# A change to a kernel

A Trainium2 kernel in Tile for eight cores. Each change is traced through the code before it is run; then its result is given, and at the end why.

## The inputs

From the reference program:

~~~python
D_MODEL = 1024
BATCH = 1
SEQ = 1024
DEPTH = 1
MEM_LEN = 256
N_MLSTM_HEADS = 4
MLSTM_HEAD_DIM = 128
MLSTM_WIDTH = N_MLSTM_HEADS * MLSTM_HEAD_DIM
CONV_WIDTH = 4
MLSTM_CHUNK = 128
N_DIFF_HEADS = 4
DIFF_QK_DIM = 64
DIFF_V_DIM = 2 * DIFF_QK_DIM
DIFF_WIDTH = N_DIFF_HEADS * DIFF_V_DIM
Q_BLOCK = 128
N_MEM_HEADS = 4
MEM_HEAD_DIM = 128
MEM_WIDTH = N_MEM_HEADS * MEM_HEAD_DIM
MIX_WIDTH = MLSTM_WIDTH + DIFF_WIDTH + MEM_WIDTH
IN_WIDTHS = (MLSTM_WIDTH, MLSTM_WIDTH, MLSTM_WIDTH,
             2 * N_DIFF_HEADS * DIFF_QK_DIM, 2 * N_DIFF_HEADS * DIFF_QK_DIM, DIFF_WIDTH, DIFF_WIDTH,
             MEM_WIDTH, MEM_WIDTH)
IN_WIDTH = 4608
NORM_EPS = 1e-6
kernel_name = 'hybrid_mlstm_diffattn_memxattn'
_first_inputs = setup_float32
_narrow_inputs = setup_float32
~~~

The reference program's inputs, by name, type and shape, before any split over the cores:

~~~text
x: bfloat16 [1, 1024, 1024]
mem: bfloat16 [1, 256, 1024]
norm_g: bfloat16 [1, 1024]
w_in: bfloat16 [1, 1024, 4608]
conv_w: bfloat16 [1, 4, 512]
conv_b: bfloat16 [1, 512]
wq_m: bfloat16 [1, 4, 128, 128]
wk_m: bfloat16 [1, 4, 128, 128]
wv_m: bfloat16 [1, 4, 128, 128]
w_if: bfloat16 [1, 1536, 8]
b_if: bfloat16 [1, 8]
mnorm_g: bfloat16 [1, 512]
skip_m: bfloat16 [1, 512]
lam_q1: bfloat16 [1, 64]
lam_k1: bfloat16 [1, 64]
lam_q2: bfloat16 [1, 64]
lam_k2: bfloat16 [1, 64]
dnorm_g: bfloat16 [1, 512]
mem_norm_g: bfloat16 [1, 1024]
w_mem_kv: bfloat16 [1, 1024, 1024]
w_out: bfloat16 [1, 1536, 1024]
final_g: bfloat16 [1024]
~~~

## The kernel

This version passes the check below.

~~~python
from collections import deque
from concourse import mybir, bass
from concourse.libnrt import PhysicalAddress, get_dma_mask_from_physical, logical_to_physical_core_id
from concourse.masks import make_identity
BF = mybir.dt.bfloat16
F32 = mybir.dt.float32
ALU = mybir.AluOpType
ACTF = mybir.ActivationFunctionType
AX = mybir.AxisListType
ENG = mybir.EngineType
GROUPS = [list(range(8))]
NEG = -1.0e30
EPS = 1e-6
HF = (slice(0, 512), slice(512, 1024))
QT = tuple(slice(i * 256, (i + 1) * 256) for i in range(4))
def input_shard_spec():
    return {"x": (None, ("core_a", "core_b", "hbm"), None)}
def bc(ap, shape):
    return ap.to_broadcast(shape)
class Ctx:
    pass
class Banks:
    def __init__(self, nc, ps, wsb, hT, bufs):
        self.bufs = bufs
        self.nc, self.ps, self.wsb, self.hT, self.q = nc, ps, wsb, hT, deque()
    def bank(self, name, shape=(128, 512), dt=F32):
        return self.ps.tile(list(shape), dt, name=name, tag="b", bufs=self.bufs)
    def add(self, cost, fn):
        self.q.append((cost, fn))
    def fill(self, t):
        while self.q and t > 0:
            cost, fn = self.q.popleft()
            fn()
            t -= cost
    def projB(self, i, evac, name):
        for hf in range(2):
            box = []
            def step(k, hf=hf, box=box):
                if k == 0:
                    box.append(self.bank("%s%d" % (name, hf)))
                    self.last = box[0]
                self.nc.tensor.matmul(box[0][:], self.wsb[:, i, k], self.hT[:, k, HF[hf]], start=(k == 0), stop=(k == 7))
            for k in range(8):
                self.add(0.263, lambda k=k, step=step: step(k))
            self.add(0, lambda hf=hf, box=box: evac(hf, box[0]))
    def projA(self, i, evac, name):
        for g in range(2):
            box = []
            def step(c, k, g=g, box=box):
                if not box:
                    box.append(self.bank("%s%d" % (name, g), (128, 4, 128)))
                t0 = (4 * g + c) * 128
                self.nc.tensor.matmul(box[0][:, c], self.hT[:, k, t0:t0 + 128], self.wsb[:, i, k],
                                      start=(k == 0), stop=(k == 7))
            for c in range(4):
                for k in range(8):
                    self.add(0.066, lambda c=c, k=k, step=step: step(c, k))
            self.add(0, lambda g=g, box=box: evac(g, box[0]))
    def silu2(self, i, th, z, name):
        def evac(h, p):
            self.nc.scalar.activation(out=th[:, HF[h]], in_=p[:], func=ACTF.Tanh, scale=0.5)
            self.nc.vector.scalar_tensor_tensor(out=z[:, HF[h]], in0=th[:, HF[h]], scalar=1.0, in1=p[:],
                                                op0=ALU.add, op1=ALU.mult)
        self.projB(i, evac, name)
def out_x(nc, g, qs=range(4)):
    if g.po:
        pass
    elif g.wide:
        g.po = [g.wide.tile([128, 512], F32, name="pos%d" % i, tag="po", bufs=4)[:, 0:QT[i].stop - QT[i].start] for i in range(4)]
    else:
        g.po = [g.B.bank("po%d" % i, (128, QT[i].stop - QT[i].start))[:] for i in range(4)]
    for i in qs:
        nc.tensor.matmul(g.po[i], g.ident[:], g.xs[:, QT[i]], start=True, stop=False)
def out_mm(nc, g, src, r0, w0, rs=range(4), qs=range(4)):
    for r in rs:
        for i in qs:
            nc.tensor.matmul(g.po[i], src[:, r0 + r], g.w_out_sb[:, w0 + r, QT[i]], start=False, stop=False)
def out_final(nc, g, src, r0, w0):
    po, fgb, junk, yo = g.po, g.fgb, g.junk, g.yo
    for i in range(4):
        for r in range(4):
            nc.tensor.matmul(po[i], src[:, r0 + r], g.w_out_sb[:, w0 + r, QT[i]], start=False, stop=(r == 3))
    ss2, pf = g.ss2, g.pf
    for i in range(4):
        nc.scalar.activation(out=junk[:, QT[i]], in_=po[i], func=ACTF.Square, accum_out=ss2[:, i:i + 1])
        if i < 3:
            nc.vector.tensor_scalar(ss2[:, 4 + i:5 + i], ss2[:, i:i + 1], 1.0 / 1024, ss2[:, 3 + i:4 + i] if i else EPS, ALU.mult, ALU.add)
        nc.vector.tensor_tensor(out=pf[:, QT[i]], in0=po[i], in1=fgb[:, QT[i]], op=ALU.mult)
    nc.scalar.activation(out=ss2[:, 7:8], in_=ss2[:, 3:4], func=ACTF.Abs_reciprocal_sqrt, scale=1.0 / 1024, bias=ss2[:, 6:7])
    nc.scalar.activation(out=yo[:, 0:448], in_=pf[:, 0:448], func=ACTF.Copy, scale=ss2[:, 7:8])
    for t in (slice(448, 768), slice(768, 1024)):
        nc.vector.tensor_scalar(yo[:, t], pf[:, t], ss2[:, 7:8], None, ALU.mult)
def collect(tc, g):
    cc, yy, yo = g.cc, g.yy, g.yo
    for arm in tc.SwitchCoreId([ENG.Pool], n=128):
        rank = arm.logical % 8
        phys = lambda r: logical_to_physical_core_id(arm.logical - rank + r, arm.node_id_4, trn_type="TRN2")
        d = phys(0)
        pa = PhysicalAddress.from_phys(d)
        if rank != 0:
            cc.remote_dma(yy[:, rank], yo[:], remote_sem=cc.sems[7 + rank], pid=pa.pnc, routing_id=pa.rid,
                          dma_engine_mask=get_dma_mask_from_physical(arm.pa.phys, d))
        else:
            cc.wait_entry_barrier(synchronizes=[yy[:]])
            for r in range(1, 8):
                n = bin(get_dma_mask_from_physical(phys(r), d)).count("1")
                cc.wait_inc(cc.sems[7 + r], n, acquire=[yy[:, r]])
def first_proj(nc, g, hook):
    cc, hT4, p0 = g.cc, g.hT4, g.p0
    for c in range(4):
        cc.wait_inc(cc.sems[c], g.inc, acquire=[hT4[:, 2 * c:2 * c + 2]])
    xp = [g.B.bank("p0_ps%d" % hf) for hf in range(2)]
    for k, hf in [(k, hf) for k in range(6) for hf in range(2)] + [(6, 0), (7, 0), (6, 1), (7, 1)]:
        if k == 4 and hf == 0:
            hook()
        nc.tensor.matmul(xp[hf][:], g.wsb[:, 0, k], g.hT[:, k, HF[hf]], start=(k == 0), stop=(k == 7))
    nc.scalar.copy(p0[:, 4:516], xp[0][:])
    nc.scalar.copy(p0[:, 516:1028], xp[1][:])
def mem_setup(nc, g):
    mss, mem, mn, memT, gT_, prmT, B, junk, ident = g.mss, g.mem, g.mn, g.memT, g.gT_, g.prmT, g.B, g.junk, g.ident
    for a in range(2):
        nc.scalar.activation(out=junk[:], in_=mem[:, a], func=ACTF.Square, accum_out=mss[:, a:a + 1])
    nc.vector.memset(g.wg[:], 0.0)
    nc.vector.memset(g.p0[:, 0:4], 0.0)
    nc.vector.tensor_copy(g.brow[:], bc(g.identf[0:8, 7:8], [8, 512]))
    nc.vector.tensor_scalar(mss[:, 0:2], mss[:, 0:2], 1.0 / 1024, EPS, ALU.mult, ALU.add)
    nc.scalar.activation(out=mss[:, 4:6], in_=mss[:, 0:2], func=ACTF.Abs_reciprocal_sqrt)
    nc.scalar.activation(out=g.warm[:, 0:1], in_=g.warm[:, 1:2], func=ACTF.Silu)
    for a in range(2):
        nc.vector.tensor_scalar(mn[a][:], mem[:, a], mss[:, 4 + a:5 + a], None, ALU.mult)
    mps = []
    for a in range(2):
        mp = B.bank("mp%d" % a, (128, 8, 128), BF)
        mps.append(mp)
        for k in range(8):
            nc.tensor.transpose(mp[:, k], mn[a][:, k * 128:(k + 1) * 128], ident[:])
    def prm_setup():
        pt_ps = B.bank("prmT", (128, 8), BF)
        nc.tensor.transpose(pt_ps[:], g.prm[:], ident[0:8, 0:8])
        nc.scalar.copy(prmT[:], pt_ps[:])
        for j in range(4):
            nc.vector.tensor_scalar(g.diagw[:, j], ident[:], prmT[:, j:j + 1], None, ALU.mult)
        nc.vector.tensor_scalar(g.mgh[:], prmT[:, 4:6], 0.5, None, ALU.mult)
    for a in range(2):
        nc.vector.tensor_tensor(out=memT[:, :, a * 128:(a + 1) * 128], in0=mps[a][:],
                                in1=bc(gT_[:, 8:16].unsqueeze(2), [128, 8, 128]), op=ALU.mult)
    g.warm_pe(2, B.bank("wpm"))
    return prm_setup
def kernel(tc, ins, outs):
    nc = tc.nc
    out = outs[0]
    pid = nc.partition_id()
    SYNC_DEP = mybir.DependencyInfo(mybir.DependencyClass.Sync, mybir.DependencyReason.DATA)
    def rows(ap, k):
        return ap.rearrange("(k p) c -> p k c", p=128)
    g = Ctx()
    with tc.sbuf_pool(name="pool", bufs=1) as pool:
        def sb(shape, dt, name):
            return pool.tile(shape, dt, name=name)
        xs = sb([128, 1024], BF, "xs")
        nc.sync.dma_start(out=xs[:], in_=ins["x"][0])
        mem = sb([128, 2, 1024], BF, "mem")
        nc.sync.dma_start(out=mem[:], in_=ins["mem"][0].rearrange("(a p) d -> p a d", p=128))
        prg = sb([16, 128], BF, "prg")
        nc.scalar.dma_start(out=prg[0:8, :], in_=ins["norm_g"][0].rearrange("(k p) -> k p", p=128))
        nc.scalar.dma_start(out=prg[8:16, :], in_=ins["mem_norm_g"][0].rearrange("(k p) -> k p", p=128))
        prm = sb([8, 128], BF, "prm")
        nc.vector.memset(prm[:], 0.0)
        role = pid // 4
        head = pid % 4
        hcol = head * 128
        wsb = sb([128, 5, 8, 128], BF, "wsb")
        w_in = ins["w_in"][0]
        def load_w(i):
            if i == 3:
                off = hcol + (1 - role) * 512 + 3072
            elif i == 4:
                off = hcol + 4096
            else:
                off = hcol + role * 1536 + 512 * i
            return nc.sync.dma_start(out=wsb[:, i], in_=rows(w_in[:, bass.ds(off, 128)], 8))
        load_w(0)
        load_w(1)
        nc.sync.dma_start(out=prm[0:4, :], in_=ins["conv_w"][0][:, bass.ds(hcol, 128)])
        for r, n in ((4, "mnorm_g"), (5, "skip_m"), (6, "dnorm_g"), (7, "conv_b")):
            nc.sync.dma_start(out=prm[r:r + 1, :], in_=ins[n][:, bass.ds(hcol, 128)])
        wm = sb([128, 3, 128], BF, "wm")
        wif = sb([128, 3, 8], BF, "wif")
        warm = sb([128, 2], F32, "warm")
        nc.vector.memset(warm[:], 1.0)
        nc.scalar.activation(out=warm[:, 0:1], in_=warm[:, 1:2], func=ACTF.Abs_reciprocal_sqrt)
        ident = sb([128, 128], BF, "ident")
        make_identity(nc, ident[:])
        identf = sb([128, 128], F32, "identf")
        nc.gpsimd.tensor_copy(identf[:], ident[:])
        maskT = sb([128, 128], BF, "maskT")
        nc.vector.memset(maskT[:], 0.0)
        nc.gpsimd.affine_select(out=maskT[:], in_=maskT[:], compare_op=ALU.is_ge, fill=NEG, base=0,
                                pattern=[[1, 128]], channel_multiplier=-1)
        junk = sb([128, 1024], F32, "junk")
        ssa = sb([128, 4], F32, "ssa")
        xn = sb([128, 1024], BF, "xn")
        gT_ = sb([128, 16], F32, "gT_")
        mine = sb([128, 8, 128], BF, "mine")
        hT = sb([128, 8, 1024], BF, "hT")
        hT4 = hT[:].rearrange("p k (r t) -> p k r t", t=128)
        prmT = sb([128, 8], F32, "prmT_sb")
        mss = sb([128, 6], F32, "mss")
        memT = sb([128, 8, 256], BF, "memT")
        mn = [sb([128, 1024], BF, "mn%d" % a) for a in range(2)]
        wT = sb([128, 3, 128], BF, "wT")
        wg = sb([128, 2, 16], BF, "wg")
        diagw = sb([128, 4, 128], BF, "diagw")
        brow = sb([8, 512], BF, "brow")
        mgh = sb([128, 2], F32, "mgh")
        p0 = sb([128, 1028], BF, "p0")
        recv = sb([128, 8, 16], F32, "recv")
        ycall = sb([128, 8, 128], BF, "ycall")
        half = (slice(0, 64), slice(64, 128))
        w_out_sb = sb([128, 12, 1024], BF, "w_out_sb")
        fgb = sb([128, 1024], BF, "fgb")
        yT = sb([128, 8, 128], BF, "yT")
        ymall = sb([128, 8, 128], BF, "ymall")
        ydall = [sb([128, 8, 128], BF, "ydall%d" % w) for w in range(2)]
        yc = sb([128, 4, 128], BF, "yc")
        zall = sb([128, 8, 128], BF, "zall")
        ym = sb([128, 4, 128], BF, "ym")
        yo = sb([128, 1024], BF, "yo")
        ss2 = sb([128, 8], F32, "ss2")
        pf = sb([128, 1024], F32, "pf")
        yy = sb([128, 8, 1024], BF, "yy")
        with tc.collective(replica_groups=GROUPS, shared_outs=[hT[:], recv[:], ycall[:], ymall[:], ydall[0][:], ydall[1][:], zall[:], yy[:]], sems=17) as cc:
            g.cc = cc
            with tc.psum_pool(name="ps", bufs=1) as ps, tc.manual_schedule(engines={ENG.PE, ENG.Activation, ENG.DVE}):
                B = Banks(nc, ps, wsb, hT, 6)
                nc.scalar.activation(out=junk[:, 0:512], in_=xs[:, 0:512], func=ACTF.Square, accum_out=ssa[:, 0:1])
                nc.vector.scalar_tensor_tensor(out=junk[:, 512:], in0=xs[:, 512:], scalar=1.0, in1=xs[:, 512:],
                                               op0=ALU.mult, op1=ALU.mult, accum_out=ssa[:, 1:2])
                nc.vector.tensor_scalar(ssa[:, 1:2], ssa[:, 1:2], 1.0 / 1024, EPS, ALU.mult, ALU.add)
                nc.scalar.activation(out=ssa[:, 3:4], in_=ssa[:, 0:1], func=ACTF.Abs_reciprocal_sqrt, scale=1.0 / 1024,
                                     bias=ssa[:, 1:2])
                wps = B.bank("wps")
                def warm_pe(n, wps):
                    for _ in range(n):
                        nc.tensor.matmul(wps[:], ident[:], xs[:, 0:512], start=True, stop=True)
                for hf in range(2):
                    nc.vector.tensor_scalar(xn[:, HF[hf]], xs[:, HF[hf]], ssa[:, 3:4], None, ALU.mult)
                warm_pe(3, wps)
                pg_ps = B.bank("pg_ps", (128, 16), BF)
                nc.tensor.transpose(pg_ps[:], prg[:], ident[0:16, 0:16])
                nc.scalar.copy(gT_[:], pg_ps[:])
                xT = []
                for c in range(4):
                    p = B.bank("xT%d" % c, (128, 2, 128), BF)
                    for k in range(2):
                        nc.tensor.transpose(p[:, k], xn[:, (2 * c + k) * 128:(2 * c + k + 1) * 128], ident[:])
                    xT.append(p)
                warm_pe(5, wps)
                if True:
                    for c in range(4):
                        sl = slice(2 * c, 2 * c + 2)
                        nc.vector.tensor_tensor(out=mine[:, sl], in0=xT[c][:],
                                                in1=bc(gT_[:, sl].unsqueeze(2), [128, 2, 128]), op=ALU.mult)
                        inc = cc.remote_dma_broadcast_einops(hT4[:, sl], mine[:, sl], remote_sem=cc.sems[c],
                                                             repeat="R p k f -> S p k R f")
                    trig0 = cc.triggers[0]
            def after_bcast(dma):
                tc.add_manual_dep(dma.ins, trig0.ins.name, SYNC_DEP, reason="queue behind gather")
                return dma
            def load_tail(trig):
                ds = [nc.sync.dma_start(out=w_out_sb[:, 4 * i:4 * i + 4], in_=rows(ins["w_out"][0][i * 512:(i + 1) * 512, :], 4))
                      for i in (2, 0, 1)]
                ds.append(nc.sync.dma_start(out=fgb[:], in_=ins["final_g"][:].unsqueeze(0).to_broadcast([128, 1024])))
                for d in ds:
                    tc.add_manual_dep(d.ins, trig.ins.name, SYNC_DEP, reason="queue order")
            for n, v in list(locals().items()):
                setattr(g, n, v)
            def send_y(dst, src, sem):
                cc.remote_dma_broadcast_einops(dst[:], src[:], remote_sem=cc.sems[sem], rearrange="R f S t -> S f R t")
            def mul_yc():
                cc.wait_inc(cc.sems[5], 16, acquire=[ycall[:]])
                nc.vector.tensor_tensor(out=yc[:], in0=ycall[:, 0:4], in1=ycall[:, 4:8], op=ALU.mult)
            def wait_y():
                cc.wait_inc(cc.sems[7], 8, acquire=[ymall[:, 0:4]])
                cc.wait_inc(cc.sems[15], 8, acquire=[zall[:, 0:4]])
                nc.vector.tensor_tensor(out=ym[:], in0=ymall[:, 0:4], in1=zall[:, 0:4], op=ALU.mult)
            def wait_yd(w):
                cc.wait_inc(cc.sems[(6, 16)[w]], 8, acquire=[ydall[w][:, 4:8]])
            g.wait_yd = wait_yd
            def send_z(z):
                cc.remote_dma_broadcast_einops(zall[:], z[:].rearrange("p (c t) -> p c t", t=128), remote_sem=cc.sems[15],
                                               rearrange="R f S t -> S f R t")
            g.send_z = send_z
            g.po = g.wide = None
            g.send_y, g.wait_y, g.mul_yc = send_y, wait_y, mul_yc
            with tc.If(pid < 4) as cmp:
                with tc.sbuf_pool(name="mpool", bufs=1) as ap, tc.psum_pool(name="mps", bufs=1) as g.ps:
                    g.B = Banks(nc, g.ps, wsb, hT, 8)
                    mlstm_arm(tc, nc, ins, g, ap)
                collect(tc, g)
            g.po = None
            with cmp.Else():
                with tc.sbuf_pool(name="dpool", bufs=1) as ap, tc.psum_pool(name="dps", bufs=1) as g.ps:
                    g.B = Banks(nc, g.ps, wsb, hT, 4)
                    diff_arm(tc, nc, ins, g, ap)
                collect(tc, g)
        with tc.If(pid == 0):
            nc.scalar.dma_start(out=out[0, 0:128, :], in_=yo[:])
            for r in (1, 2, 3, 4, 5, 6, 7):
                eng = nc.sync if r % 2 else nc.scalar
                eng.dma_start(out=out[0, r * 128:(r + 1) * 128, :], in_=yy[:, r])
def mlstm_arm(tc, nc, ins, g, pool):
    cc = g.cc
    sb = lambda shape, dt, name: pool.tile(shape, dt, name=name)
    ident, identf, maskT, wm, wg, memT, mgh = g.ident, g.identf, g.maskT, g.wm, g.wg, g.memT, g.mgh
    recv, yT, ycall, hT, xm = g.recv, g.yT, g.ycall, g.hT, g.p0
    SC = 128.0 ** -0.5
    B = g.B
    bank, add, fill, mm = B.bank, B.add, B.fill, nc.tensor.matmul
    bsel = sb([128, 8], BF, "bsel")
    nc.sync.dma_start(out=bsel[:], in_=ins["b_if"][:, :].to_broadcast([128, 8]))
    for j, n in enumerate(("wq_m", "wk_m", "wv_m")):
        g.after_bcast(nc.sync.dma_start(out=wm[:, j], in_=ins[n][0][bass.ds(g.head, 1), :, :].rearrange("o d e -> d (o e)")))
    g.after_bcast(nc.sync.dma_start(out=g.wif[:], in_=ins["w_if"][0].rearrange("(j c) g -> c j g", c=512)[bass.ds(g.hcol, 128)]))
    g.after_bcast(g.load_w(3))
    g.after_bcast(g.load_w(2))
    wkv = sb([128, 2, 8, 128], BF, "wkv")
    for j in range(2):
        g.after_bcast(nc.sync.dma_start(out=wkv[:, j], in_=g.rows(ins["w_mem_kv"][0][:, bass.ds(g.hcol + 512 * j, 128)], 8)))
    onesf = sb([128, 128], F32, "onesf")
    nc.gpsimd.memset(onesf[:], 1.0)
    zf = sb([128, 128], F32, "zf")
    nc.gpsimd.memset(zf[:], 0.0)
    tri = sb([128, 128], F32, "tri")
    nc.gpsimd.affine_select(out=tri[:], in_=onesf[:], compare_op=ALU.is_ge, fill=0.0, base=0,
                            pattern=[[1, 128]], channel_multiplier=-1)
    u2 = sb([40, 128], BF, "u2")
    nc.gpsimd.memset(u2[:], 0.0)
    nG = sb([8, 128], F32, "nG")
    nG2 = sb([40, 128], BF, "nG2")
    nc.gpsimd.memset(nG2[:], 0.0)
    selc = sb([40, 8, 128], BF, "selc")
    nM2 = sb([40, 128], BF, "nM2")
    nc.gpsimd.memset(selc[:], 0.0)
    nc.gpsimd.memset(nM2[:], 0.0)
    for r0 in (0, 32):
        nc.gpsimd.tensor_copy(selc[r0:r0 + 8], bc(identf[r0:r0 + 8, r0:r0 + 8].unsqueeze(2), [8, 8, 128]))
    bsend = sb([128, 8, 2], F32, "bsend")
    nc.gpsimd.memset(bsend[:], 0.0)
    nc.gpsimd.tensor_scalar(bsend[:, 0:4], bsel[:].rearrange("p (a s) -> p s a", a=2), 0.25, 1.0, ALU.mult, ALU.mult)
    xcv = sb([128, 1024], BF, "xcv")
    gsb = sb([128, 8, 16], F32, "gsb")
    kn = sb([128, 8, 128], BF, "kn")
    va = sb([128, 8, 129], BF, "va")
    nc.gpsimd.memset(va[:, :, 128:129], 1.0)
    qT = sb([128, 1024], BF, "qT")
    kT = sb([128, 1024], BF, "kT")
    tho = sb([128, 8, 128], BF, "tho")
    sx = sb([128, 1024], BF, "sx")
    thz, zm = (sb([128, 1024], BF, n) for n in ("thz", "zm"))
    qcT = sb([128, 1024], BF, "qcT")
    kmT = sb([128, 256], BF, "kmT")
    vm = sb([128, 2, 129], BF, "vm")
    nc.gpsimd.memset(vm[:, :, 128:129], 1.0)
    mxn = sb([128, 8], F32, "mxn")
    pn = sb([128, 8, 256], BF, "pn")
    pT = sb([128, 2, 1024], BF, "pT")
    ocn = sb([128, 8, 128], BF, "ocn")
    rdc = sb([128, 8], F32, "rdc")
    ycT = sb([128, 8, 128], BF, "ycT")
    warm2 = sb([128, 1], F32, "warm2")
    mhalf = sb([128, 4], F32, "mhalf")
    nc.gpsimd.memset(mhalf[:], -0.5)
    def q_rows(lhs, rhs, evac, name):
        for h in range(2):
            def go(h=h):
                p = bank("%s%d" % (name, h), (128, 4, 128))
                for c in range(4):
                    mm(p[:, c], lhs(4 * h + c), rhs(4 * h + c), start=True, stop=True)
                evac(h, p)
            add(0.27, go)
    def q_cols(w, src, evac, name):
        for hf in range(2):
            def go(hf=hf):
                p = bank("%s%d" % (name, hf))
                mm(p[:], w, src[:, HF[hf]], start=True, stop=True)
                evac(hf, p)
            add(0.263, go)
    def act_copy(dst, scale=1.0):
        return lambda h, p: nc.scalar.activation(out=dst(h), in_=p[:], func=ACTF.Copy, scale=scale)
    def dve_copy(dst, scale=1.0):
        return lambda h, p: nc.vector.tensor_scalar(dst(h), p[:], scale, None, ALU.mult)
    with tc.manual_schedule(engines={ENG.PE, ENG.Activation, ENG.DVE, ENG.Pool}):
        prm_setup = mem_setup(nc, g)
        first_proj(nc, g, prm_setup)
        wT_ps = bank("wT_ps", (128, 3, 128), BF)
        cv = []
        for hf in range(2):
            p = bank("cv%d" % hf)
            cv.append(p)
            mm(p[:], g.prm[:], g.brow[:], start=True, stop=False)
            for j in range(4):
                mm(p[:], g.diagw[:, j], xm[:, 1 + j + hf * 512:1 + j + hf * 512 + 512], start=False, stop=(j == 3))
            if hf == 0:
                for j in range(3):
                    nc.tensor.transpose(wT_ps[:, j], wm[:, j], ident[:])
                nc.vector.tensor_copy(g.wT[:], wT_ps[:])
        B.projA(1, lambda h, p: nc.scalar.activation(out=tho[:, 4 * h:4 * h + 4], in_=p[:], func=ACTF.Tanh, scale=0.5), "om_ps")
        wg_ps = bank("wg_ps", (128, 2, 8))
        mm(wg_ps[:, 0], g.wT[:, 0], g.wif[:, 0], start=True, stop=False)
        mm(wg_ps[:, 0], g.wT[:, 1], g.wif[:, 1], start=False, stop=True)
        mm(wg_ps[:, 1], g.wT[:, 2], g.wif[:, 2], start=True, stop=True)
        for hf in range(2):
            nc.scalar.activation(out=xcv[:, HF[hf]], in_=cv[hf][:], func=ACTF.Silu)
            if hf == 0:
                nc.scalar.copy(wg[:, :, 0:8].rearrange("p j (s a) -> p j a s", a=2), wg_ps[:].rearrange("p j (a s) -> p j a s", a=2))
        fill(0.5)
        gp = bank("gp", (128, 8, 16))
        for c in range(8):
            if c == 4:
                fill(0.3)
            mm(gp[:, c], xm[:, 4 + c * 128:132 + c * 128], wg[:, 1], start=True, stop=False)
            mm(gp[:, c], xcv[:, c * 128:(c + 1) * 128], wg[:, 0], start=False, stop=True)
        nc.vector.tensor_tensor(out=gsb[:].rearrange("p s (c a) -> p c s a", a=2), in0=gp[:].rearrange("p c (s a) -> p c s a", a=2),
                                in1=bc(bsend[:].unsqueeze(1), [128, 8, 8, 2]), op=ALU.add)
        cc.remote_dma_broadcast_einops(recv[:], gsb[:], remote_sem=cc.sems[4], rearrange="R p S f -> S p R f")
        g.load_tail(cc.triggers[-1])
        nc.gpsimd.tensor_scalar(sx[:], xcv[:], mgh[:, 1:2], 1.0, ALU.mult, ALU.mult)
        om_rest = list(B.q)
        B.q.clear()
        q_rows(lambda c: xm[:, 4 + c * 128:132 + c * 128], lambda c: wm[:, 2], dve_copy(lambda h: va[:, 4 * h:4 * h + 4, 0:128]), "v_ps")
        nc.scalar.activation(out=warm2[:], in_=onesf[:, 0:1], func=ACTF.Softplus)
        q_rows(lambda c: xcv[:, c * 128:(c + 1) * 128], lambda c: wm[:, 1], act_copy(lambda h: kn[:, 4 * h:4 * h + 4], SC), "k_ps")
        kTp, qTp = {}, {}
        q_cols(wm[:, 0], xcv, lambda h, p: qTp.__setitem__(h, p), "q_ps")
        q_cols(wm[:, 1], xcv, lambda h, p: kTp.__setitem__(h, p), "kT_ps")
        qcopy = lambda h: nc.scalar.activation(out=qT[:, HF[h]], in_=qTp[h][:], func=ACTF.Copy)
        fill(100)
        km_ps = bank("km_ps", (128, 256))
        for k in range(8):
            mm(km_ps[:], wkv[:, 0, k], memT[:, k], start=(k == 0), stop=(k == 7))
        B.q.extend(om_rest)
        B.projB(3, act_copy(lambda h: qcT[:, HF[h]], SC), "qc_ps")
        def vm_go(a):
            p = bank("vm_ps%d" % a, (128, 128))
            for k in range(8):
                mm(p[:], memT[:, k, a * 128:(a + 1) * 128], wkv[:, 1, k], start=(k == 0), stop=(k == 7))
            nc.scalar.copy(vm[:, a, 0:128], p[:])
        msp = {}
        def ms_mm(i):
            p = msp[i] = bank("ms_ps%d" % i, (128, 2, 256))
            for c in range(2):
                t0 = (i * 2 + c) * 128
                mm(p[:, c], qcT[:, t0:t0 + 128], kmT[:], start=True, stop=True)
        def ms_red(i):
            nc.vector.tensor_reduce(out=mxn[:, i * 2:i * 2 + 2], in_=msp[i][:], axis=AX.X, op=ALU.max, negate=True)
        def ms_exp(i):
            for c in range(2):
                nc.scalar.activation(out=pn[:, 2 * i + c], in_=msp[i][:, c], func=ACTF.Exp, bias=mxn[:, 2 * i + c:2 * i + c + 1])
        def p_tr(h):
            p = bank("pT_ps%d" % h, (128, 2, 512), BF)
            for c in range(4):
                for a in range(2):
                    nc.tensor.transpose(p[:, a, c * 128:(c + 1) * 128], pn[:, 4 * h + c, a * 128:(a + 1) * 128], ident[:])
            return lambda: nc.scalar.copy(pT[:, :, HF[h]], p[:])
        cc.wait_inc(cc.sems[4], 8, acquire=[recv[:]])
        gw = sb([128, 10, 8], F32, "gw")
        fa, fe, fl_, lf, P_, F_, u = (gw[:, i] for i in range(7))
        gts = sb([128, 16], F32, "gts")
        R_ = sb([128, 9], F32, "R_")
        nc.vector.memset(R_[:, 0:1], 0.0)
        nc.vector.memset(P_[:, 0:1], 0.0)
        nc.vector.tensor_reduce(out=gts[:], in_=recv[:, 0:4].rearrange("p r f -> p f r"), axis=AX.X, op=ALU.add)
        gt2 = gts[:].rearrange("p (c a) -> p c a", a=2)
        f_ap, i_ap = gt2[:, :, 1], gt2[:, :, 0]
        nc.scalar.activation(out=lf, in_=f_ap, func=ACTF.Softplus, scale=-1.0)
        for h in range(2):
            qcopy(h)
        nc.scalar.activation(out=warm2[:], in_=lf[:, 0:1], func=ACTF.Exp)
        for h in range(2):
            if h:
                nc.vector.tensor_tensor_scan(out=P_[:, 1:8], data0=onesf[:, 0:7], data1=lf[:, 0:7], initial=0.0,
                                             op0=ALU.mult, op1=ALU.add)
            dve_copy(lambda h: kT[:, HF[h]], SC)(h, kTp[h])
        fill(0.8)
        F_ps = bank("F_ps", (128, 8))[:]
        mm(F_ps, tri[:], lf, start=True, stop=False)
        mm(F_ps, onesf[:], P_, start=False, stop=True)
        nc.vector.tensor_tensor(out=u, in0=i_ap, in1=F_ps, op=ALU.add)
        nc.vector.tensor_copy(F_, F_ps)
        nc.vector.tensor_copy(kmT[:], km_ps[:])
        fill(0.5)
        uT_ps = bank("uT_ps", (8, 128))
        nc.tensor.transpose(uT_ps[:], u, identf[:])
        Lm = sb([8, 128], F32, "Lm")
        nc.vector.tensor_tensor_scan(out=Lm[:], data0=zf[0:8, :], data1=uT_ps[:], initial=0.0, op0=ALU.max, op1=ALU.max)
        cmx = sb([8, 128], F32, "cmx")
        nc.vector.tensor_copy(cmx[:], bc(Lm[:, 127:128], [8, 128]))
        nc.vector.tensor_copy(u2[0:8, :], uT_ps[:])
        nc.vector.tensor_tensor(out=u2[32:40, :], in0=uT_ps[:], in1=u2[0:8, :], op=ALU.subtract)
        fill(0.78)
        cm_ps = bank("cm_ps", (128, 8))
        mm(cm_ps[:], cmx[:], identf[0:8, 0:8], start=True, stop=True)
        nc.vector.tensor_tensor_scan(out=R_[:, 1:9], data0=zf[:, 0:8], data1=cm_ps[:], initial=0.0, op0=ALU.max, op1=ALU.max)
        mbs = [bank("mb%d" % h, (128, 4, 128)) for h in range(2)]
        mm(mbs[0][:], ident[:], bc(maskT[:].unsqueeze(1), [128, 4, 128]), start=True, stop=False)
        rc_ps = bank("rc_ps", (8, 1))
        mm(rc_ps[:], R_[0:1, 0:8], onesf[0:1, 0:1], start=True, stop=True)
        nM = sb([8, 128], F32, "nM")
        mm(mbs[1][:], ident[:], bc(maskT[:].unsqueeze(1), [128, 4, 128]), start=True, stop=False)
        rc_sb = sb([8, 1], F32, "rc_sb")
        nc.vector.tensor_copy(rc_sb[:], rc_ps[:])
        nc.vector.tensor_scalar(nM[:], Lm[:], rc_sb[:], -1.0, ALU.max, ALU.mult)
        nc.vector.tensor_copy(nM2[0:8, :], nM[:])
        nc.vector.tensor_tensor(out=nM2[32:40, :], in0=nM[:], in1=nM2[0:8, :], op=ALU.subtract)
        E = sb([128, 4, 8], F32, "E")
        Ee = sb([128, 4, 8], F32, "Ee")
        nc.vector.tensor_scalar(nG[:], nM[:], rc_sb[:], None, ALU.add)
        nc.vector.tensor_copy(nG2[0:8, :], nG[:])
        nc.vector.tensor_tensor(out=nG2[32:40, :], in0=nG[:], in1=nG2[0:8, :], op=ALU.subtract)
        nc.vector.tensor_tensor(out=E[:, 0], in0=u, in1=R_[:, 1:9], op=ALU.subtract)
        nc.vector.tensor_tensor(out=E[:, 1], in0=R_[:, 0:8], in1=R_[:, 1:9], op=ALU.subtract)
        D = sb([128, 8, 128], BF, "D")
        W = sb([128, 8, 128], BF, "W")
        vw = sb([128, 8, 129], BF, "vw")
        Gb = sb([128, 7, 128], BF, "Gb")
        qs = sb([128, 7, 128], BF, "qs")
        for h in range(2):
            mm(mbs[h][:], u2[:], selc[:, 4 * h:4 * h + 4].rearrange("p c t -> p (c t)"), start=False, stop=False)
        fill(0.3)
        nMt_ps = bank("nMt_ps", (128, 8))
        nc.tensor.transpose(nMt_ps[:], nM[:], identf[0:8, 0:8])
        for c in range(8):
            mm(mbs[c // 4][:, c % 4], selc[:, c], nM2[:], start=False, stop=(c % 4 == 3))
        nc.vector.tensor_tensor(out=E[:, 3], in0=nMt_ps[:], in1=F_, op=ALU.add)
        wR, dec, floor = Ee[:, 0], Ee[:, 1], Ee[:, 3]
        nc.scalar.activation(out=Ee[:, 0:2], in_=E[:, 0:2], func=ACTF.Exp)
        for h in range(2):
            nc.scalar.activation(out=D[:, 4 * h:4 * h + 4], in_=mbs[h][:], func=ACTF.Exp)
        for c in range(3):
            nc.vector.tensor_scalar(vw[:, c], va[:, c], wR[:, c:c + 1], None, ALU.mult)
        for c in range(3, 7):
            nc.gpsimd.tensor_scalar(vw[:, c], va[:, c], wR[:, c:c + 1], 1.0, ALU.mult, ALU.mult)
        scp = []
        for h in range(2):
            p = bank("sc_ps%d" % h, (128, 4, 128))
            for c in range(4):
                t = slice((4 * h + c) * 128, (4 * h + c + 1) * 128)
                mm(p[:, c], kT[:, t], qT[:, t], start=True, stop=True)
            scp.append(p)
        gb = [bank("gb%d" % h, (128, 4, 128)) for h in range(2)]
        for c in range(1, 8):
            mm(gb[c // 4][:, c % 4], selc[:, c], nG2[:], start=True, stop=True)
        nc.scalar.activation(out=Gb[:, 0:3], in_=gb[0][:, 1:4], func=ACTF.Exp)
        nc.scalar.activation(out=Gb[:, 3:7], in_=gb[1][:], func=ACTF.Exp)
        Cf = sb([128, 7, 129], F32, "Cf")
        Cb = sb([128, 7, 129], BF, "Cb")
        kvp = [None] * 3
        def kv(i):
            kvp[i] = bank("kvp%d" % i, (128, 3, 129))
            for c in range(3 * i, min(3 * i + 3, 7)):
                mm(kvp[i][:, c % 3], kn[:, c], vw[:, c], start=True, stop=True)
        def cf(c):
            k = kvp[c // 3][:, c % 3]
            if c == 0:
                nc.vector.tensor_copy(Cf[:, 0], k)
            else:
                nc.vector.scalar_tensor_tensor(out=Cf[:, c], in0=Cf[:, c - 1], scalar=dec[:, c:c + 1], in1=k,
                                               op0=ALU.mult, op1=ALU.add)
            nc.scalar.copy(Cb[:, c], Cf[:, c])
        def w_go(h):
            nc.vector.tensor_tensor(out=W[:, 4 * h:4 * h + 4], in0=scp[h][:], in1=D[:, 4 * h:4 * h + 4], op=ALU.mult)
        avp = {}
        def av_mm(c0):
            n = min(3, 8 - c0)
            p = avp[c0] = bank("oc%d" % c0, (128, 3, 129))
            for c in range(c0, c0 + n):
                for a in range(2):
                    mm(p[:, c - c0], pT[:, a, c * 128:(c + 1) * 128], vm[:, a], start=(a == 0), stop=(a == 1))
        def av_rd(c0):
            n = min(3, 8 - c0)
            nc.vector.reciprocal(rdc[:, c0:c0 + n], avp[c0][:, 0:n, 128])
        def av_ev(c0):
            for c in range(c0, min(c0 + 3, 8)):
                src = avp[c0][:, c - c0, 0:128]
                if c0 == 3:
                    nc.vector.tensor_scalar(ocn[:, c], src, rdc[:, c:c + 1], None, ALU.mult)
                else:
                    nc.scalar.activation(out=ocn[:, c], in_=src, func=ACTF.Copy, scale=rdc[:, c:c + 1])
        def yd_mm(i):
            out_mm(nc, g, g.ydall[0], 4, 4, [i // 2], range(i % 2 * 2, i % 2 * 2 + 2))
        def oct_go():
            for h in range(2):
                p = bank("ocT%d" % h, (128, 4, 128), BF)
                for c in range(4):
                    if 4 * h + c == 3:
                        g.wait_yd(0)
                    if 2 < 4 * h + c < 5:
                        yd_mm(4 * h + c - 3)
                    nc.tensor.transpose(p[:, c], ocn[:, 4 * h + c], ident[:])
                if h:
                    yd_mm(2)
                    yd_mm(3)
                    nc.vector.tensor_scalar(ycT[:, 4:8], p[:], 0.5, None, ALU.mult)
                else:
                    nc.scalar.activation(out=ycT[:, 0:4], in_=p[:], func=ACTF.Copy, scale=0.5)
            cc.remote_dma_broadcast_einops(ycall[:], ycT[:], remote_sem=cc.sems[5], rearrange="R f S t -> S f R t")
        for i in range(3):
            kv(i)
        w_go(0)
        w_go(1)
        for c in range(3):
            cf(c)
        q3 = qT[:].rearrange("p (c t) -> p c t", t=128)
        nc.gpsimd.tensor_tensor(out=qs[:, 0:3], in0=q3[:, 1:4], in1=Gb[:, 0:3], op=ALU.mult)
        nc.gpsimd.tensor_tensor(out=qs[:, 3:7], in0=q3[:, 4:8], in1=Gb[:, 3:7], op=ALU.mult)
        for c in range(3, 7):
            cf(c)
        nc.scalar.activation(out=Ee[:, 3], in_=E[:, 3], func=ACTF.Exp)
        while len(B.q) > 18:
            fill(0.01)
        ht = sb([128, 8, 128], F32, "ht")
        hs = sb([128, 4, 8], F32, "hs")
        hj = sb([128, 128], F32, "hj")
        hj2 = sb([128, 128], F32, "hj2")
        rd = sb([128, 6, 8], F32, "rd")
        dn = sb([128, 8], F32, "dn")
        for c0 in (0, 3, 6):
            cs = range(c0, min(c0 + 3, 8))
            n = len(cs)
            np_ = bank("np%d" % c0, (128, 3, 129))
            if c0 == 3:
                fill(1.3)
            for c in cs:
                mm(np_[:, c - c0], W[:, c], va[:, c], start=True, stop=(c == 0))
                if c:
                    mm(np_[:, c - c0], qs[:, c - 1], Cb[:, c - 1], start=False, stop=True)
            for c in cs:
                nc.vector.scalar_tensor_tensor(out=ht[:, c], in0=tho[:, c], scalar=1.0, in1=np_[:, c - c0, 0:128],
                                               op0=ALU.add, op1=ALU.mult, accum_out=hs[:, 0, c:c + 1])
                if c < 5:
                    nc.scalar.activation(out=hj[:], in_=ht[:, c], func=ACTF.Square, accum_out=hs[:, 1, c:c + 1])
            nc.vector.tensor_copy(dn[:, c0:c0 + n], np_[:, 0:n, 128])
        for c in range(5, 8):
            nc.vector.scalar_tensor_tensor(out=hj2[:], in0=ht[:, c], scalar=1.0, in1=ht[:, c], op0=ALU.mult, op1=ALU.mult,
                                           accum_out=hs[:, 1, c:c + 1])
        fill(100)
        for i in range(4):
            ms_mm(i)
        for a in range(2):
            vm_go(a)
        zps = {}
        B.projB(2, lambda h, p: zps.__setitem__(h, p), "zm_ps")
        def yn_s(h):
            q = slice(4 * h, 4 * h + 4)
            nc.vector.scalar_tensor_tensor(out=rd[:, 5, q], in0=rd[:, 4, q], scalar=0.5, in1=s_[:, q], op0=ALU.mult, op1=ALU.mult)
            if h:
                nc.vector.scalar_tensor_tensor(out=hs[:, 3, q], in0=hs[:, 2, q], scalar=-1.0, in1=rd[:, 5, q], op0=ALU.mult, op1=ALU.mult)
        nc.vector.scalar_tensor_tensor(out=rd[:, 0], in0=dn[:], scalar=-1.0, in1=dn[:], op0=ALU.mult, op1=ALU.max)
        nc.vector.tensor_tensor(out=rd[:, 0], in0=rd[:, 0], in1=floor, op=ALU.max)
        nc.vector.reciprocal(rd[:, 1], rd[:, 0])
        s_ = rd[:, 1]
        nc.vector.tensor_scalar(hs[:, 2], hs[:, 0], 1.0 / 128, None, ALU.mult)
        nc.vector.scalar_tensor_tensor(out=hs[:, 3], in0=hs[:, 2], scalar=-1.0, in1=hs[:, 2], op0=ALU.mult, op1=ALU.mult)
        nc.vector.scalar_tensor_tensor(out=hs[:, 3], in0=hs[:, 1], scalar=1.0 / 128, in1=hs[:, 3], op0=ALU.mult, op1=ALU.add)
        nc.vector.tensor_tensor(out=rd[:, 2], in0=s_, in1=s_, op=ALU.mult)
        nc.vector.scalar_tensor_tensor(out=rd[:, 2], in0=rd[:, 2], scalar=0.25, in1=hs[:, 3], op0=ALU.mult, op1=ALU.mult)
        nc.vector.tensor_scalar(rd[:, 2], rd[:, 2], 0.0, EPS, ALU.max, ALU.add)
        for h in range(2):
            q = slice(4 * h, 4 * h + 4)
            nc.gpsimd.tensor_tensor(out=rd[:, 4, q], in0=rd[:, 2, q], in1=mhalf[:], op=ALU.pow)
        for i in range(3):
            ms_red(i)
            ms_exp(i)
        yn_s(0)
        yn = sb([128, 8, 128], BF, "yn")
        yp = [bank("yp%d" % h, (128, 4, 128), BF) for h in range(2)]
        def yn_go(c):
            nc.vector.tensor_scalar(yn[:, c], ht[:, c], hs[:, 2, c:c + 1], rd[:, 5, c:c + 1], ALU.subtract, ALU.mult)
        def z_th(h):
            nc.scalar.activation(out=thz[:, HF[h]], in_=zps[h][:], func=ACTF.Tanh, scale=0.5)
        def z_mul(h):
            nc.vector.scalar_tensor_tensor(out=zm[:, HF[h]], in0=thz[:, HF[h]], scalar=1.0, in1=zps[h][:], op0=ALU.add, op1=ALU.mult)
        def yp_go(h):
            for c in range(4):
                nc.tensor.transpose(yp[h][:, c], yn[:, 4 * h + c], ident[:])
            nc.vector.scalar_tensor_tensor(out=yT[:, 4 * h:4 * h + 4], in0=yp[h][:], scalar=mgh[:, 0:1],
                                           in1=sx[:, HF[h]].rearrange("p (c t) -> p c t", t=128), op0=ALU.mult, op1=ALU.add)
        for c in range(4):
            yn_go(c)
            if c == 1:
                yn_s(1)
        ms_red(3)
        ms_exp(3)
        fill(2.5)
        for c in range(4, 8):
            yn_go(c)
        yp_go(0)
        fill(0.7)
        z_th(0)
        yp_go(1)
        g.send_y(g.ymall, yT, 7)
        z_mul(0)
        fill(100)
        pev = [p_tr(h) for h in range(2)]
        z_th(1)
        z_mul(1)
        g.send_z(zm)
        out_x(nc, g)
        for h in range(2):
            pev[h]()
        av_mm(0)
        av_mm(3)
        av_mm(6)
        av_rd(0)
        av_ev(0)
        av_rd(3)
        av_rd(6)
        av_ev(3)
        av_ev(6)
        g.wait_y()
        oct_go()
        nc.scalar.activation(out=warm2[:], in_=g.mss[:, 0:1], func=ACTF.Abs_reciprocal_sqrt)
        out_mm(nc, g, g.ydall[0], 4, 4, [2, 3])
        out_mm(nc, g, g.ym, 0, 0)
        g.mul_yc()
        out_final(nc, g, g.yc, 0, 8)
        g.wait_yd(1)
def diff_arm(tc, nc, ins, g, pool):
    cc = g.cc
    sb = lambda shape, dt, name: pool.tile(shape, dt, name=name)
    ident, p0, yT, ycall, half = g.ident, g.p0, g.yT, g.ycall, g.half
    B = g.B
    bank, add, fill, mm = B.bank, B.add, B.fill, nc.tensor.matmul
    s_pool = tc.psum_pool(name="dsp", bufs=1)
    sps = s_pool.__enter__()
    lv = sb([128, 4, 64], BF, "lv")
    for j, n in enumerate(("lam_q1", "lam_k1", "lam_q2", "lam_k2")):
        nc.sync.dma_start(out=lv[:, j], in_=ins[n][:, :].to_broadcast([128, 64]))
    g.after_bcast(g.load_w(2))
    g.after_bcast(g.load_w(4))
    g.after_bcast(g.load_w(3))
    g.load_tail(g.trig0)
    lp = sb([128, 2, 64], F32, "lp")
    lm = sb([128, 4], F32, "lm")
    dg = sb([128, 1], F32, "dg")
    mask = sb([128, 128], BF, "mask")
    nc.gpsimd.memset(mask[:], 0.0)
    nc.gpsimd.affine_select(out=mask[:], in_=mask[:], compare_op=ALU.is_ge, fill=NEG, base=0,
                            pattern=[[-1, 128]], channel_multiplier=1)
    mhalf = sb([128, 1], F32, "mhalf")
    nc.gpsimd.memset(mhalf[:], -0.5)
    va = sb([128, 8, 128], BF, "vda")
    yTw = [yT, sb([128, 8, 128], BF, "yT1")]
    nc.gpsimd.memset(yTw[0][:, 4:8], 0.0)
    nc.gpsimd.memset(yTw[1][:, 0:4], 0.0)
    kT = sb([128, 1024], BF, "kTd")
    on = sb([128, 8, 128], BF, "on")
    nmx = sb([128, 8, 2], F32, "nmx")
    ls = sb([128, 8, 2], F32, "ls")
    rl = sb([128, 8, 2], F32, "rl")
    cf = sb([128, 8], F32, "cf")
    oss = sb([128, 4, 8], F32, "oss")
    dj = sb([128, 128], F32, "dj")
    thz, zd, zc = (sb([128, 1024], BF, n) for n in ("thz", "zd", "zc"))
    nlam = lm[:, 2:3]
    P, dcs, pdTs, os_, ops = {}, {}, {}, {}, {}
    def exp_go(j, m, src, n):
        nc.scalar.activation(out=P[j][:, m, 0:n], in_=src, func=ACTF.Exp, bias=nmx[:, j, m:m + 1], accum_out=ls[:, j, m:m + 1])
    def S7(m):
        t, n = slice(4 + 7 * 128, 4 + 8 * 128), 1024
        if m == 0:
            P[7] = pool.tile([128, 2, 1024], BF, name="P7", tag="P", bufs=4)
        d = sps.tile([128, 1024], F32, name="s7_%d" % m, tag="s", bufs=2)
        for g0 in (0, 512):
            mm(d[:, g0:g0 + 512], p0[half[m], t], kT[half[m], g0:g0 + 512], start=True, stop=(g0 == 0))
        mm(d[:, n - 128:n], ident[:], mask[:], start=False, stop=True)
        nc.vector.tensor_reduce(out=nmx[:, 7, m:m + 1], in_=d[:], axis=AX.X, op=ALU.max, negate=True)
        exp_go(7, m, d[:], n)
    def S(j):
        t = slice(4 + j * 128, 4 + (j + 1) * 128)
        n = (j + 1) * 128
        P[j] = pool.tile([128, 2, 1024], BF, name="P%d" % j, tag="P", bufs=4)
        if j < 4:
            tile_ = sps.tile([128, 2, 512], F32, name="s%d" % j, tag="s", bufs=2)
            dst = [tile_[:, m] for m in range(2)]
        else:
            dst = [sps.tile([128, 1024], F32, name="s%d_%d" % (j, m), tag="s", bufs=2) for m in range(2)]
        for g0 in range(0, n, 512):
            g1 = min(g0 + 512, n)
            for m in range(2):
                mm(dst[m][:, g0:g1], p0[half[m], t], kT[half[m], g0:g1], start=True, stop=(g1 < n))
        for m in range(2):
            mm(dst[m][:, n - 128:n], ident[:], mask[:], start=False, stop=True)
            if j >= 4:
                nc.vector.tensor_reduce(out=nmx[:, j, m:m + 1], in_=dst[m][:, 0:n], axis=AX.X, op=ALU.max, negate=True)
                exp_go(j, m, dst[m][:, 0:n], n)
        if j < 4:
            nc.vector.tensor_reduce(out=nmx[:, j], in_=tile_[:, :, 0:n], axis=AX.X, op=ALU.max, negate=True)
            for m in range(2):
                exp_go(j, m, tile_[:, m, 0:n], n)
    def C(j):
        nc.vector.reciprocal(rl[:, j], ls[:, j])
        nc.vector.scalar_tensor_tensor(out=cf[:, j:j + 1], in0=ls[:, j, 0:1], scalar=nlam, in1=rl[:, j, 1:2], op0=ALU.mult, op1=ALU.mult)
        dcs[j] = pool.tile([128, 128], BF, name="dc%d" % j, tag="dc", bufs=4)
        nc.vector.tensor_scalar(dcs[j][:], ident[:], cf[:, j:j + 1], None, ALU.mult)
    def T(j):
        pdTs[j] = pool.tile([128, 1024], BF, name="pdT%d" % j, tag="pdT", bufs=4)
        ev = []
        for i0 in range(0, j + 1, 4):
            i1 = min(i0 + 4, j + 1)
            if j >= 6 and (j == 6 or not i0):
                if not i0:
                    pw = sps.tile([128, 2, 512], F32, name="pT%d" % j, tag="s", bufs=2)
                p = pw[:, i0 // 4]
            else:
                p = bank("pT%d_%d" % (j, i0))
            for i in range(i0, i1):
                o = slice((i - i0) * 128, (i - i0 + 1) * 128)
                mm(p[:, o], P[j][:, 0, i * 128:(i + 1) * 128], ident[:], start=True, stop=False)
                mm(p[:, o], P[j][:, 1, i * 128:(i + 1) * 128], dcs[j][:], start=False, stop=True)
            ev.append((pdTs[j][:, i0 * 128:i1 * 128], p[:, 0:(i1 - i0) * 128]))
            if j < 6 or i0:
                for dst, src in ev:
                    if dst is ev[0][0] and (j >= 6 or not i0):
                        nc.scalar.copy(dst, src)
                    else:
                        nc.vector.tensor_copy(dst, src)
                ev = []
    def A(j):
        o = os_[j] = bank("o%d" % j, (128, 128))
        for i in range(j + 1):
            mm(o[:], pdTs[j][:, i * 128:(i + 1) * 128], va[:, i], start=(i == 0), stop=(i == j))
        nc.scalar.activation(out=dj[:], in_=o[:], func=ACTF.Square, scale=rl[:, j, 0:1], accum_out=oss[:, 0, j:j + 1])
        eng = nc.vector if j > 4 else nc.gpsimd
        eng.tensor_scalar(oss[:, 1, j:j + 1], oss[:, 0, j:j + 1], 1.0 / 128, EPS, ALU.mult, ALU.add)
        nc.gpsimd.tensor_tensor(out=oss[:, 2, j:j + 1], in0=oss[:, 1, j:j + 1], in1=mhalf[:], op=ALU.pow)
    def Y1(j):
        nc.vector.tensor_scalar(on[:, j], os_[j][:], oss[:, 2, j:j + 1], rl[:, j, 0:1], ALU.mult, ALU.mult)
    def warm(j, n):
        w = sps.tile([128, 1024], F32, name="w%d" % j, tag="s", bufs=2)[:, 0:512]
        for _ in range(n):
            mm(w, ident[:], pdTs[j][:, 0:512], start=True, stop=True)
    def Y2(j0, j1, mid=()):
        op = bank("op%d" % j0, (128, 4, 128), BF)
        for j in range(j0, j1):
            if j == 7:
                out_mm(nc, g, g.ym, 0, 0, mid)
            nc.tensor.transpose(op[:, j - j0], on[:, j], ident[:])
        return lambda: nc.vector.scalar_tensor_tensor(out=yTw[j0 // 4][:, j0:j1], in0=op[:, 0:j1 - j0], scalar=dg[:],
                                                      in1=zd[:, j0 * 128:j1 * 128].rearrange("p (c t) -> p c t", t=128),
                                                      op0=ALU.mult, op1=ALU.mult)
    if True:
        nc.scalar.activation(out=g.warm[:, 0:1], in_=g.warm[:, 1:2], func=ACTF.Tanh)
        cc.wait_inc(cc.sems[4], 8, acquire=[g.recv[:]])
        first_proj(nc, g, lambda: None)
        def k_ev(h, p):
            if h:
                nc.vector.tensor_scalar(kT[:, HF[h]], p[:], 0.125, None, ALU.mult)
            else:
                nc.scalar.activation(out=kT[:, HF[h]], in_=p[:], func=ACTF.Copy, scale=0.125)
        B.projB(1, k_ev, "k_ps")
        fill(100)
        pt_ps = bank("prmT", (128, 8), BF)
        nc.tensor.transpose(pt_ps[:], g.prm[:], ident[0:8, 0:8])
        nc.scalar.copy(g.prmT[:], pt_ps[:])
        for j in range(2):
            nc.vector.tensor_tensor(out=lp[:, j], in0=lv[:, 2 * j], in1=lv[:, 2 * j + 1], op=ALU.mult)
        nc.vector.tensor_reduce(out=lm[:, 0:2], in_=lp[:], axis=AX.X, op=ALU.add)
        nc.scalar.activation(out=lm[:, 0:2], in_=lm[:, 0:2], func=ACTF.Exp)
        nc.vector.tensor_scalar(lm[:, 2:3], lm[:, 1:2], lm[:, 0:1], -0.2, ALU.subtract, ALU.add)
        nc.vector.tensor_scalar(dg[:], g.prmT[:, 6:7], 0.5 * 0.8, None, ALU.mult)
        B.projA(2, lambda h, p: nc.scalar.copy(va[:, 4 * h:4 * h + 4, 0:128], p[:]), "v_ps")
        B.silu2(4, thz, zc, "zc_ps")
        add(0, lambda: cc.remote_dma_broadcast_einops(ycall[:], zc[:].rearrange("p (c t) -> p c t", t=128), remote_sem=cc.sems[5],
                                                      rearrange="R f S t -> S f R t"))
        B.silu2(3, thz, zd, "zd_ps")
        for j in range(7):
            if j >= 4:
                Y1(j - 4)
            S(j)
            if j:
                C(j - 1)
            if j < 2 or 3 < j < 7:
                fill(2.1)
                while B.q and B.q[0][0] == 0:
                    fill(0.001)
                    break
            if j >= 2:
                T(j - 2)
            if j >= 3:
                A(j - 3)
    with tc.manual_schedule(engines={ENG.PE, ENG.Activation, ENG.DVE, ENG.Pool}):
        S7(0)
        T(5)
        S7(1)
        C(6)
        Y1(3)
        B.q.pop()
        fill(100)
        zp = B.last
        A(4)
        C(7)
        Y2(0, 4)()
        g.send_y(g.ydall[0], yTw[0], 6)
        Y1(4)
        T(6)
        nc.scalar.activation(out=thz[:, HF[1]], in_=zp[:], func=ACTF.Tanh, scale=0.5)
        T(7)
        A(5)
        A(6)
        g.wait_y()
        Y1(5)
        A(7)
        nc.vector.scalar_tensor_tensor(out=zd[:, HF[1]], in0=thz[:, HF[1]], scalar=1.0, in1=zp[:], op0=ALU.add, op1=ALU.mult)
        nc.scalar.activation(out=dj[:, 0:1], in_=lm[:, 0:1], func=ACTF.Abs_reciprocal_sqrt)
        s_pool.__exit__(None, None, None)
        o_pool = tc.psum_pool(name="dop", bufs=1)
        g.wide = o_pool.__enter__()
        out_x(nc, g)
        out_mm(nc, g, g.ym, 0, 0, [0, 1])
        Y1(6)
        Y1(7)
        Y2(4, 6)()
        ev = Y2(6, 8, [2])
        out_mm(nc, g, g.ym, 0, 0, [3])
        g.mul_yc()
        ev()
        g.send_y(g.ydall[1], yTw[1], 16)
        out_mm(nc, g, g.yc, 0, 8)
        g.wait_yd(0)
        g.wait_yd(1)
        out_final(nc, g, g.ydall[1], 4, 4)
        o_pool.__exit__(None, None, None)
~~~

## The check

Each version is built for the chip and then run in the instruction-level simulator with its race detector on. The run must end, and the outputs must be finite and agree with the reference within bounds. A version can fail by a data race, a semaphore race, a deadlock, NaN or inf, wrong values, a read of memory that it has not written, or a refusal by the build. The simulator fills memory that was never written with NaN and refuses most reads of bytes that still belong to an earlier tile. Tile gives a tile its slot at its first write; tiles of one tag take their slots in the order in which the code first writes them, while other ready work may be reordered; a deadlock over slots is found when the kernel is built.

## Change 1, to the kernel above

~~~diff
--- before.py
+++ after.py
@@ -304,11 +304,11 @@
                     g.B = Banks(nc, g.ps, wsb, hT, 4)
                     diff_arm(tc, nc, ins, g, ap)
                 collect(tc, g)
+            g.wait_yd(1)
         with tc.If(pid == 0):
-            nc.scalar.dma_start(out=out[0, 0:128, :], in_=yo[:])
-            for r in (1, 2, 3, 4, 5, 6, 7):
+            for r in (1, 2, 3, 0, 4, 5, 6, 7):
                 eng = nc.sync if r % 2 else nc.scalar
-                eng.dma_start(out=out[0, r * 128:(r + 1) * 128, :], in_=yy[:, r])
+                eng.dma_start(out=out[0, r * 128:(r + 1) * 128, :], in_=yy[:, r] if r else yo[:])
 def mlstm_arm(tc, nc, ins, g, pool):
     cc = g.cc
     sb = lambda shape, dt, name: pool.tile(shape, dt, name=name)
~~~

### Trace

1. The single hunk does two things.
   - After the If/Else, still inside `tc.collective`, it adds `g.wait_yd(1)`. That touches semaphore 16 and `ydall[1][:, 4:8]`, on all eight cores.
   - In the `pid == 0` block, the separate store of `yo` is folded into the loop `(1, 2, 3, 0, 4, 5, 6, 7)`. It touches `out`, `yo`, `yy` and the sync and scalar queues.

2. Output loop, run by hand.
   - r = 1 is odd, so `nc.sync` stores `yy[:, 1]` to rows 128:256. r = 2 goes to scalar and r = 3 to sync.
   - r = 0 is falsy, so scalar stores `yo[:]` to rows 0:128. r = 4 goes to scalar, and the last, r = 7, to sync with rows 896:1024.
   - `yo` is `[128, 1024]` BF and `yy[:, r]` is `[128, 1024]` BF, so the shapes and types agree.
   - Every row block is written exactly once.

3. Does core 0 still read written bytes? `yo` is written by `out_final` in three pieces, 0:448, 448:768 and 768:1024, covering all 1024 columns. `yy[:, 1..7]` is acquired in `collect` on rank 0 through `cc.sems[7 + r]`, semaphores 8 to 14. `yy[:, 0]` is never filled, and the conditional expression does not read it. Putting r = 0 fourth changes only queue position. This half closes on those lines.

4. The added wait expands to `cc.wait_inc(cc.sems[(6, 16)[w]], 8, acquire=[ydall[w][:, 4:8]])` with w = 1, which is semaphore 16 and an amount of 8. Who increments semaphore 16? The only sender naming it is `g.send_y(g.ydall[1], yTw[1], 16)` in `diff_arm`, executed once on each of cores 4 to 7. `collect` uses 7 + rank, at most 14; `send_z` uses 15; the other sends use 0 to 7. No other line sends to 16.

5. How many units arrive per core? The acquired slice `[:, 4:8]` has four source slots, one for each diff core, and the wait takes 8, so each sender contributes 2. Semaphore 7 agrees: four mLSTM cores send `ymall`, and the wait is 8 over `ymall[:, 0:4]`. Semaphore 4 seems to disagree, with 8 for all of `recv[:]`. However, `send_y(g.ymall, ...)`, the z send and the gate send on 4 are all made by mLSTM cores only, and only `recv[:, 0:4]` is reduced, so four senders again give 8. Semaphore 5 has eight senders and a wait of 16. The supply on semaphore 16 is therefore exactly 8 on every core.

6. Who already takes those 8?
   - On cores 0 to 3, `mlstm_arm` ends with `g.wait_yd(1)`, and the diff does not remove it.
   - On cores 4 to 7, `diff_arm` calls `g.wait_yd(1)` just before `out_final`.
   - Every core thus waits for 8 once in its arm, and the new line makes a second wait for 8 on the same path.

7. Can the second wait be met by the same 8? The call is `wait_inc` with an amount, not a wait for an absolute level. In the unchanged code each path names each semaphore that gains increments on its core in exactly one wait, with an amount equal to its whole supply. The mLSTM arm even waits for `ydall[1]` at its end, with no later use of the data there, which fits waits that account for every increment. Read as "n further increments", the second wait needs 16 in total against 8 sent. The body of `wait_inc` is not printed; if it only tested a level of at least 8, the second wait would pass at once.

8. Could a later send supply the missing 8? After the arms there is `collect`, whose remote writes go to semaphores 8 to 14 on core 0, and then the new wait. Nothing after it sends to 16. The Trainium skill's hang page names an unsatisfiable semaphore wait as a usual cause of a kernel-level hang, which is this shape.

9. Could another fault come first? The new wait adds no tile, bank or operand. Its acquire on `ydall[1]` comes after the arms' readers, and no new write to those bytes appears. No race shows earlier than the wait.

10. Weighing: the output loop is sound. The second wait on semaphore 16 asks each core for 8 increments after the only 8 are spoken for, on every schedule. The forecast is a hang, with the unprinted body of `wait_inc` as the remaining doubt.

Verdict before the run: it deadlocks (chance of passing: 8 in 100).

### Result

The version deadlocked.

~~~text
concourse.bass_interp.DeadlockException: Deadlock detected!
 Core 6 deadlocked waiting for Sem97 (barrier_Pool_Activation_PE_DVE_SP_release), sem=0 is_ge 1 in instruction I-5391
 Core 6 deadlocked waiting for Sem97 (barrier_Pool_Activation_PE_DVE_SP_release), sem=0 is_ge 1 in instruction I-5389
~~~

## Trying a fix

Steps 6 to 8 found it: the added `g.wait_yd(1)` raises semaphore 16's announced total to 16 against 8 sent. Core 6, a diff core, likely hangs because the kernel end awaits announced counts. Its arm must keep its wait before `out_final`, so the join's line goes.

~~~diff
--- before.py
+++ after.py
@@ -305,5 +305,4 @@
                     diff_arm(tc, nc, ins, g, ap)
                 collect(tc, g)
-            g.wait_yd(1)
         with tc.If(pid == 0):
             for r in (1, 2, 3, 0, 4, 5, 6, 7):
~~~

Each core again announces 8 on semaphore 16 inside its arm, which equals the four diff senders at 2 each, so every announced count can be reached. The store loop of the change stays: `yo[:]` goes out fourth, on the scalar queue, and each row block is still written once. The risk left is a second fault in that loop, hidden by the hang; the shapes, the writers of `yo` and the acquired slices of `yy` show none. Chance of passing: 96 in 100.

The patched version passed the check.

The run confirms that without the join's line the kernel ends and its outputs agree; the patched version was not run on a chip. The patch cures the fault. It gives up the change's announcement after the join and keeps the reordered stores, which pass with it. The code shows no other place as good: dropping the last line of `mlstm_arm` would leave 8 + 8 on the diff cores.

## Why change 1 failed

The rule that decides the case is a settled fact of the tools: called as in this kernel, `cc.wait_inc` itself only declares that a semaphore will gain a count, further counts on one path add up, and each count announced in this way is waited for at the end of the kernel, with or without a later access to the acquired buffer. Before the change each arm declared exactly what the senders supply, so the end wait could be met. Nothing after the join touches `ydall[1]`, so no access there needed the new line. On a chip (not run) the increments would be missing as well, and the skill's hang page names unsatisfiable semaphore waits as a cause of hangs.

The trace in hindsight. The forecast was right. Steps 4, 5 and 8 hold and decided it, together with the totals in steps 6 and 7.

Step 6 is false for cores 0 to 3: "Every core thus waits for 8 once in its arm". There the call only declares the count; `mlstm_arm` never acts on `ydall[1]` after it, so nothing in that arm waits. On cores 4 to 7 `out_final` does wait. Step 6's "the new line makes a second wait" and step 7's "The mLSTM arm even waits for `ydall[1]` at its end" are false in the same way: both calls only declare a count, and the waiting for it comes at the end of the kernel.

Step 7 left open the unprinted body of `wait_inc`; its reading as further increments is settled, and step 10's remaining doubt closes with it. The patched version keeps the output loop, which bears out steps 2 and 3.

To carry over. When a `wait_inc` is added or moved, sum the counts declared on its semaphore along each path and compare with what the semaphore will gain on that core; a declaration with no later access still has to be met at the end of the kernel.
